# A change to a kernel

A Trainium2 kernel in Tile for eight cores. Each change is traced through the code before it is run; then its result is given, and at the end why.

## The inputs

From the reference program:

~~~python
D_MODEL = 1024
BATCH = 1
SEQ = 1024
DEPTH = 2
N_MIXERS = 2
N_ATTN_LAYERS = (DEPTH + 1) // 2
N_POOL_LAYERS = DEPTH // 2
GRID_W = 64
EPS = 1e-6
HEAD_DIM = 64
N_HEADS = D_MODEL // HEAD_DIM
N_KV_HEADS = 4
GQA_GROUP = N_HEADS // N_KV_HEADS
Q_BLOCK = 128
ROPE_THETA = 10000.0
ROPE_PAIRS = HEAD_DIM // 4
QKV_DIM = (N_HEADS + 2 * N_KV_HEADS) * HEAD_DIM
POOL_WINDOWS = (2, 4, 8, 16)
N_POOL_GROUPS = len(POOL_WINDOWS)
POOL_GROUP_W = D_MODEL // N_POOL_GROUPS
MEM_LEN = 256
X_HEADS = 4
X_HEAD_DIM = D_MODEL // X_HEADS
D_FF = 2816
CONV_W = 3
kernel_name = "hybrid_axial_gqa_pool_encoder"
_drawn_inputs = setup_float32
def setup_float32(seed: int = 0) -> dict:
    key = jax.random.key(0)
    ks = jax.random.split(key, 24)
    f32 = jnp.float32
    def nrm(k, shape, scale):
        return jax.random.normal(k, shape, f32) * scale
    def gain(k, shape):
        return 1.0 + 0.05 * jax.random.normal(k, shape, f32)
    na, nb = N_ATTN_LAYERS, N_POOL_LAYERS
    return {
        "x": nrm(ks[0], (BATCH, SEQ, D_MODEL), 1.0),
        "mem": nrm(ks[1], (BATCH, MEM_LEN, D_MODEL), 1.0),
        "attn_norm": gain(ks[2], (na, D_MODEL)),
        "attn_w_qkv": nrm(ks[3], (na, D_MODEL, QKV_DIM), D_MODEL ** -0.5),
        "attn_q_gain": gain(ks[4], (na, HEAD_DIM)),
        "attn_k_gain": gain(ks[5], (na, HEAD_DIM)),
        "attn_w_o": nrm(ks[6], (na, N_HEADS * HEAD_DIM, D_MODEL), (N_HEADS * HEAD_DIM) ** -0.5),
        "pool_norm": gain(ks[7], (nb, D_MODEL)),
        "pool_w": nrm(ks[8], (nb, N_POOL_GROUPS, POOL_GROUP_W, POOL_GROUP_W), POOL_GROUP_W ** -0.5),
        "pool_scale": gain(ks[9], (nb, D_MODEL)),
        "xattn_norm": gain(ks[10], (DEPTH, D_MODEL)),
        "mem_norm": gain(ks[11], (DEPTH, D_MODEL)),
        "xattn_w_q": nrm(ks[12], (DEPTH, D_MODEL, D_MODEL), D_MODEL ** -0.5),
        "xattn_w_kv": nrm(ks[13], (DEPTH, D_MODEL, 2 * D_MODEL), D_MODEL ** -0.5),
        "xattn_w_o": nrm(ks[14], (DEPTH, D_MODEL, D_MODEL), D_MODEL ** -0.5),
        "ffn_norm": gain(ks[15], (DEPTH, D_MODEL)),
        "ffn_w_up": nrm(ks[16], (DEPTH, D_MODEL, 2 * D_FF), D_MODEL ** -0.5),
        "ffn_conv_w": nrm(ks[17], (DEPTH, CONV_W, 2 * D_FF), CONV_W ** -0.5),
        "ffn_conv_b": nrm(ks[18], (DEPTH, 2 * D_FF), 0.02),
        "ffn_w_down": nrm(ks[19], (DEPTH, D_FF, D_MODEL), D_FF ** -0.5),
        "final_norm": gain(ks[20], (D_MODEL,)),
    }
def setup_float32(seed=0):
    import zlib
    import numpy as np
    out = dict(_drawn_inputs(seed))
    spreads = {}
    factors = {'attn_norm': 8.0,
     'attn_q_gain': 8.0,
     'attn_k_gain': 8.0,
     'xattn_norm': 7.677,
     'mem_norm': 5.33,
     'ffn_conv_b': 9.59,
     'pool_norm': 3.791,
     'pool_scale': 3.934,
     'ffn_norm': 3.691}
    for name, (base, spread) in spreads.items():
        noise = np.random.default_rng([zlib.crc32(name.encode()), seed]).standard_normal(out[name].shape)
        drawn = base * np.exp(spread * noise) if base else spread * noise
        out[name] = __import__('jax').numpy.asarray(drawn.astype(out[name].dtype))
    for name, factor in factors.items():
        out[name] = (out[name] * factor).astype(out[name].dtype)
    return out
def setup_inputs():
    return {k: jnp.asarray(v).astype(jnp.bfloat16) for k, v in setup_float32(0).items()}
~~~

## The kernel

This version passes the check below. Parts that the changes do not touch are left out, as marked.

~~~python
import ml_dtypes
import numpy as np
import concourse.tile as tile
import concourse.bass as bass
from concourse import mybir
from concourse.libnrt import PhysicalAddress, get_dma_mask_from_physical
AF = mybir.ActivationFunctionType
OP = mybir.AluOpType
AX = mybir.AxisListType
BF = mybir.dt.bfloat16
F16 = mybir.dt.float16
F32 = mybir.dt.float32
F32R = mybir.dt.float32r
PSUM = bass.MemoryType.PSUM
GRP = [list(range(8))]
S = 1024
WINS = (2, 4, 8, 16)
def input_shard_spec():
    return {
        "x": (None, ("core_a", "core_b", "hbm"), None),
        "mem": (None, "hbm", None),
        "xattn_w_q": (None, None, ("core_a", "core_b")),
        "xattn_w_o": (None, ("core_a", "core_b"), None),
        "ffn_w_down": (None, "hbm", None),
    }
def _rope_tables():
    t = np.arange(S)
    inv = 10000.0 ** (-np.arange(16, dtype=np.float64) / 16)
    ang = np.stack([(t // 64)[:, None] * inv, (t % 64)[:, None] * inv], 1)
    cs = np.concatenate([np.cos(ang).reshape(S, 32), np.sin(ang).reshape(S, 32)], 1)
    return cs.reshape(8, 128, 64).astype(np.float32)
# ... lines 32 to 56 left out
def kernel(tc, ins, outs):
    nc = tc.nc
    V, A, G, PE = nc.vector, nc.scalar, nc.gpsimd, nc.tensor
    out = outs[0]
    rope_d = nc.inline_tensor(_rope_tables(), name="rope_tab")
    half_d = nc.inline_tensor(_half_tables(), name="half_tab")
    id_d = nc.inline_tensor(np.eye(128, dtype=np.float16), name="id_tab")
    idb_d = nc.inline_tensor(np.eye(128).astype(ml_dtypes.bfloat16), name="idb_tab")
    pid = nc.partition_id()
    from contextlib import ExitStack
    with ExitStack() as ctx:
        pool = lambda name, bufs=1, **kw: ctx.enter_context(tc.tile_pool(name=name, bufs=bufs, **kw))
        cp = pool("const")
        wk = pool("work")
        psum = {}
        psum_cm = tc.tile_pool(name="ps", bufs=1, space=PSUM)
        psum["p"] = psum_cm.__enter__()
        def ps(shape, dt=F32, name="p1"):
            return psum["p"].tile(shape, dt, name=name, tag="p1", bufs=4)
        def ps2(name="p2"):
            return psum["p"].tile([128, 1024], F32, name=name, tag="p2", bufs=2)
        def psa(name):
            return psum["p"].tile([128, 512], F32, name=name, tag="pa", bufs=4)
        fp = pool("ffnw")
        mp = pool("mem")
        early = tc.tile_pool(name="early", bufs=1)
        ep = early.__enter__()
# ... lines 84 to 87 left out
        def after(inst, earlier):
            tc.add_manual_dep(inst.ins, earlier.ins.name,
                              mybir.DependencyInfo(mybir.DependencyClass.NoSync, mybir.DependencyReason.DATA),
                              reason="act table set")
        def switch_table(name, prev=None):
            t = A.preload_act_table_set(name)
            after(t, last_fn[0])
            if prev is not None:
                after(t, prev)
            table[0] = t
        def tabled(inst):
            after(inst, table[0])
            last_fn[0] = inst
            return inst
        xb = cp.tile([128, 1024], BF, name="xb")
        nc.sync.dma_start(out=xb[:], in_=ins["x"][0])
        grow0 = cp.tile([8, 128], BF, name="grow0")
        nc.scalar.dma_start(out=grow0[:], in_=ins["attn_norm"][0].rearrange("(c p) -> c p", p=128))
        idb = cp.tile([128, 128], BF, name="idb")
        nc.scalar.dma_start(out=idb[:], in_=idb_d[:, :])
        rope = cp.tile([128, 64], F32, name="rope")
        nc.sync.dma_start(out=rope[:], in_=rope_d[bass.ds(pid, 1), :, :].rearrange("o p f -> (o p) f"))
        idh = cp.tile([128, 128], F16, name="idh")
        nc.sync.dma_start(out=idh[:], in_=id_d[:, :])
        qkg = cp.tile([128, 128], BF, name="qkg")
        nc.sync.dma_start(out=qkg[:, 0:64], in_=ins["attn_q_gain"][0:1, :].to_broadcast([128, 64]))
        nc.sync.dma_start(out=qkg[:, 64:128], in_=ins["attn_k_gain"][0:1, :].to_broadcast([128, 64]))
        wqkv_v = ins["attn_w_qkv"][0].rearrange("(k p) n -> p k n", p=128)
        wqkv = []
        for i, c0 in enumerate((1024, 0, 512)):
            w_ = ep.tile([128, 8, 512], BF, name=f"wqkv{i}", tag=f"wq{i}")
            for k in (0, 4):
                nc.sync.dma_start(out=w_[:, k:k + 4], in_=wqkv_v[:, k:k + 4, c0:c0 + 512])
            wqkv.append(w_)
        memb = mp.tile([128, 1024], BF, name="memb")
        nc.sync.dma_start(out=memb[:], in_=ins["mem"][0])
        grow = cp.tile([56, 128], BF, name="grow")
        for i, (nm, j) in enumerate([("pool_norm", 0), ("xattn_norm", 0), ("xattn_norm", 1),
                                     ("mem_norm", 0), ("mem_norm", 1), ("ffn_norm", 0), ("ffn_norm", 1)]):
            nc.sync.dma_start(out=grow[i * 8:(i + 1) * 8, :], in_=ins[nm][j].rearrange("(c p) -> c p", p=128))
        half = cp.tile([128, 1032], F16, name="half")
        nc.sync.dma_start(out=half[:], in_=half_d[bass.ds(pid, 1), :, :].rearrange("o p f -> (o p) f"))
        cwt = [cp.tile([88, 128], BF, name=f"cwt{l}") for l in range(2)]
        for l in range(2):
            for t in range(4):
                src = ins["ffn_conv_w"][l, t] if t < 3 else ins["ffn_conv_b"][l]
                src = src.rearrange("(g c p) -> g c p", g=2, p=128)[:, bass.ds(m_idx * 11, 11), :]
                nc.sync.dma_start(out=cwt[l][t * 22:t * 22 + 22, :], in_=src)
        def hold(dma, inst):
            tc.add_manual_dep(dma.ins, inst.ins.name,
                              mybir.DependencyInfo(mybir.DependencyClass.Sync, mybir.DependencyReason.DATA),
                              reason="transfer order")
        xw = []
        def load_xw(l, gate):
            wkk = mp.tile([128, 8, 256], BF, name="xwk")
            hold(nc.sync.dma_start(out=wkk[:], in_=ins["xattn_w_kv"][l].rearrange("(k p) n -> p k n", p=128)[:, :, bass.ds(h_idx * 256, 256)]), gate)
            wvv = mp.tile([128, 8, 256], BF, name="xwv")
            hold(nc.sync.dma_start(out=wvv[:], in_=ins["xattn_w_kv"][l].rearrange("(k p) n -> p k n", p=128)[:, :, bass.ds(h_idx * 256 + 1024, 256)]), gate)
            wq = mp.tile([128, 8, 256], BF, name="xwq")
            hold(nc.sync.dma_start(out=wq[:], in_=ins["xattn_w_q"][l].rearrange("(k p) n -> p k n", p=128)), gate)
            wo_ = mp.tile([128, 2, 1024], BF, name="xwo")
            hold(nc.sync.dma_start(out=wo_[:], in_=ins["xattn_w_o"][l].rearrange("(k p) n -> p k n", p=128)), gate)
            xw.append((wq, wkk, wvv, wo_))
        NB = (3, 3, 3, 2)
        OFF = (0, 3, 6, 9)
# ... lines 153 to 155 left out
        def dma(out, in_, gate):
            d = nc.sync.dma_start(out=out, in_=in_)
            if gate is not None:
                hold(d, gate)
        def load_ffn(l, b, rp, gate=None):
            n = NB[b] * 128
            wg = rp.tile([128, 8, n], BF, name=f"wg{b}")
            dma(out=wg[:], in_=up_v[l][:, :, bass.ds(m_idx * 1408 + OFF[b] * 128, n)], gate=gate)
            wv = rp.tile([128, 8, n], BF, name=f"wv{b}")
            dma(out=wv[:], in_=up_v[l][:, :, bass.ds(m_idx * 1408 + (2816 + OFF[b] * 128), n)], gate=gate)
            ffw[l, b] = (wg, wv)
            if l == 0:
                load_wd(l, b, rp, gate)
        wds = {}
        def load_wd(l, b, rp, gate=None):
            wd = rp.tile([128, NB[b], 1024], BF, name=f"wd{b}")
            dma(out=wd[:], in_=dn_v[l][:, OFF[b]:OFF[b] + NB[b], :], gate=gate)
            wds[l, b] = wd
        def late_consts(gate):
            fing = cp.tile([128, 1024], BF, name="fing")
            hold(nc.sync.dma_start(out=fing[:], in_=ins["final_norm"][:].unsqueeze(0).to_broadcast([128, 1024])), gate)
            pscl = ep.tile([128, 1024], BF, name="pscl", tag="e2a")
            hold(nc.sync.dma_start(out=pscl[:], in_=ins["pool_scale"][0:1, :].to_broadcast([128, 1024])), gate)
            pw = ep.tile([128, 8, 256], BF, name="pw")
            hold(nc.sync.dma_start(out=pw[:], in_=ins["pool_w"][0].rearrange("g (k p) n -> p (g k) n", p=128)), gate)
            pws = cp.tile([128, 8, 256], F16, name="pws")
            pscl_v = pscl[:].rearrange("p (g n) -> p g n", g=4)
            for k in range(2):
                G.tensor_tensor(pws[:].rearrange("p (g k) n -> p g k n", k=2)[:, :, k, :],
                                pw[:].rearrange("p (g k) n -> p g k n", k=2)[:, :, k, :], pscl_v, op=OP.mult)
            return fing, pws
        epsb = cp.tile([128, 2], F32, name="epsb")
        V.memset(epsb[:, 0:1], 1e-6)
        V.memset(epsb[:, 1:2], 64e-6)
        ga = cp.tile([128, 8], F32, name="ga")
        pt = ps([128, 8], BF)
        PE.transpose(pt[:], grow0[:], idb[0:8, 0:8])
        V.tensor_copy(ga[:], pt[:])
        gains = {}
        def load_gains():
            gT = cp.tile([128, 56], F32, name="gT")
            pt = ps([128, 56], BF)
            PE.transpose(pt[:], grow[:], idb[0:56, 0:56])
            V.tensor_copy(gT[:], pt[:])
            for i, nm in enumerate(["pool", "x0", "x1", "m0", "m1", "f0", "f1"]):
                gains[nm] = gT[:, i * 8:(i + 1) * 8]
        def rstd_of(src, n, name):
            sq = wk.tile([128, 1024], BF, name="sq")
            ss = wk.tile([128, 1], F32, name="ss", bufs=2)
            A.activation(sq[:], src, AF.Square, accum_out=ss[:])
            ln = wk.tile([128, 1], F32, name="ln", bufs=2)
            tabled(A.activation(ln[:], ss[:], AF.Ln, bias=epsb[:, 0:1], scale=1.0 / n))
            r = wk.tile([128, 1], F32, name="rs", bufs=2)
            tabled(A.activation(r[:], ln[:], AF.Exp, scale=-0.5))
            return r
        def normed(src, name="h16"):
            sq = wk.tile([128, 1024], BF, name="sq")
            ss = wk.tile([128, 3], F32, name="ss2", bufs=2)
            for n in range(2):
                A.activation(sq[:, n * 512:(n + 1) * 512], src[:, n * 512:(n + 1) * 512], AF.Square, accum_out=ss[:, n:n + 1])
            V.tensor_tensor(ss[:, 2:3], ss[:, 0:1], ss[:, 1:2], op=OP.add)
            ln = wk.tile([128, 1], F32, name="ln", bufs=2)
            tabled(A.activation(ln[:], ss[:, 2:3], AF.Ln, bias=epsb[:, 0:1], scale=1.0 / 1024))
            r = wk.tile([128, 1], F32, name="rs", bufs=2)
            tabled(A.activation(r[:], ln[:], AF.Exp, scale=-0.5))
            h = wk.tile([128, 1024], F16, name=name)
            V.tensor_scalar(h[:, 0:512], src[:, 0:512], r[:], None, op0=OP.mult)
            A.activation(h[:, 512:1024], src[:, 512:1024], AF.Copy, scale=r[:])
            return h
        def add_x(px):
            for n in range(2):
                sl = slice(n * 512, (n + 1) * 512)
                V.tensor_tensor(x32[:, sl], px[n][:], x32[:, sl], op=OP.add)
        def transposed(h, gain, dst, off=0):
            for hf in range(2):
                pt = ps([128, 4, 128], F16)
                for c in range(4):
                    PE.transpose(pt[:, c, :], h[:, (hf * 4 + c) * 128:(hf * 4 + c + 1) * 128], idh[:])
                d = dst[:, hf * 4:hf * 4 + 4, off:off + 128]
                if gain is None:
                    if hf == 0:
                        V.tensor_copy(d, pt[:])
                    else:
                        A.copy(d, pt[:])
                elif hf == 0:
                    V.tensor_tensor(d, pt[:], gain[:, 0:4].unsqueeze(2).to_broadcast([128, 4, 128]), op=OP.mult)
                else:
                    for c in range(4):
                        last_copy[0] = A.activation(dst[:, 4 + c, off:off + 128], pt[:, c, :], AF.Copy, scale=gain[:, 4 + c:5 + c])
        ptx = [ps([128, 4, 128], BF) for _ in range(2)]
        hhT = ep.tile([128, 8, 128], F16, name="hhT", tag="e2c")
        hlT = ep.tile([128, 8, 128], F16, name="hlT", tag="e2a")
# ... lines 248 to 254 left out
        idf = cp.tile([128, 128], F32, name="idf")
        V.tensor_copy(idf[:], idh[:])
        rt = {}
        for i, nm in enumerate("qk"):
# ... lines 259 to 261 left out
            t_ = ep.tile([128, 4, 2, 16], F32, name=f"rt{nm}")
# ... lines 263 to 265 left out
        sq0 = wk.tile([128, 1024], BF, name="sq")
        ss0 = wk.tile([128, 1], F32, name="ss0")
        A.activation(sq0[:], xb[:], AF.Square, accum_out=ss0[:])
        ln0 = wk.tile([128, 1], F32, name="ln0")
        tabled(A.activation(ln0[:], ss0[:], AF.Ln, bias=epsb[:, 0:1], scale=1.0 / 1024))
        r0 = wk.tile([128, 1], F32, name="r0")
        tabled(A.activation(r0[:], ln0[:], AF.Exp, scale=-0.5))
        r2 = wk.tile([128, 1], F32, name="r2")
        tabled(A.activation(r2[:], ln0[:], AF.Exp, scale=-1.0))
        lnr = wk.tile([128, 2], F32, name="lnr")
        V.tensor_scalar(lnr[:, 0:1], ln0[:], -0.5, None, op0=OP.mult)
        V.tensor_scalar(lnr[:, 1:2], ln0[:], -0.5, float(np.log(8.0)), op0=OP.mult, op1=OP.add)
        pkv = ps([128, 512])
# ... lines 279 to 282 left out
        pq = [ps2(f"pq{n}") for n in range(2)]
        def q_proj(n):
            for hx in (hhT, hlT):
                for k in range(8):
                    PE.matmul(pq[n][:, 0:512], hx[:, k], wqkv[1 + n][:, k],
                              start=(hx is hhT and k == 0), stop=(hx is hlT and k == 7))
        def rope_apply(src, H, nm, dst):
            sq = ep.tile([128, H, 64], F32, name="sqh" + nm)
            A.activation(sq[:], src, AF.Square)
            ss = ep.tile([128, H], F32, name="ssh" + nm)
            V.tensor_reduce(ss[:], sq[:], axis=AX.X, op=OP.add)
            ln = ep.tile([128, H], F32, name="lnh" + nm)
            tabled(A.activation(ln[:], ss[:], AF.Ln, bias=epsb[:, 1:2], scale=r2[:]))
            r = ep.tile([128, H], F32, name="rsh" + nm)
            b = 0 if nm == "q" else 1
            tabled(A.activation(r[:], ln[:], AF.Exp, scale=-0.5, bias=lnr[:, b:b + 1]))
            xs = src.rearrange("p h (a t f) -> p (h a) t f", a=2, t=2)
            x1, x2 = xs[:, :, 0, :], xs[:, :, 1, :]
            tb = lambda j: rt[nm][:, j].unsqueeze(1).to_broadcast([128, H, 2, 16])
            f = lambda ap: ap.rearrange("p (h a) f -> p h a f", a=2)
            t1, t2, t3, t4 = [ep.tile([128, 8, 2, 16], F32, name=f"r{i}{nm}", tag=f"r{i}")[:, 0:H] for i in range(4)]
            o = ep.tile([128, 8, 2, 2, 16], F32, name="ro" + nm, tag="ro")[:, 0:H]
            V.tensor_tensor(t1, f(x1), tb(0), op=OP.mult)
            V.tensor_tensor(t2, f(x2), tb(3), op=OP.mult)
            V.tensor_tensor(t3, f(x2), tb(2), op=OP.mult)
            V.tensor_tensor(t4, f(x1), tb(1), op=OP.mult)
            V.tensor_tensor(o[:, :, :, 0, :], t1, t2, op=OP.subtract)
            V.tensor_tensor(o[:, :, :, 1, :], t3, t4, op=OP.add)
            return V.tensor_tensor(dst, o.rearrange("p h a t f -> p h (a t f)"),
                                   r[:].unsqueeze(2).to_broadcast([128, H, 64]), op=OP.mult)
        vmine = cp.tile([128, 4, 65], F16, name="vmine")
        V.memset(vmine[:], 1.0)
        A.activation(vmine[:, :, 0:64], pkv[:, 256:512].rearrange("p (g d) -> p g d", g=4), AF.Copy, scale=r0[:])
        k16 = ep.tile([128, 4, 64], F32, name="k16")
        q_proj(0)
        rope_apply(pkv[:, 0:256].rearrange("p (g d) -> p g d", g=4), 4, "k", k16[:])
        ktm = ep.tile([64, 4, 128], F32R, name="ktm")
        pt = ps([64, 4, 128])
        for g in range(4):
            PE.transpose(pt[:, g, :], k16[:, g, :], idf[:])
        V.tensor_copy(ktm[:], pt[:])
        q_proj(1)
        KT = ep.tile([128, 8, 512], F32R, name="KT")
        Vall = ep.tile([128, 8, 260], F16, name="Vall")
        G.memset(KT[64:128].bitcast(F32), 1.0)
        with tc.collective(replica_groups=GRP, shared_outs=[KT[0:64], Vall[:]], sems=1) as cc:
            (sem,) = cc.sems
            i2 = cc.remote_dma_broadcast_einops(Vall[:], vmine[:].rearrange("p g f -> p (g f)"), remote_sem=sem, repeat="R p f -> S p R f")
            i1 = cc.remote_dma_broadcast_einops(KT[0:64], ktm[:].rearrange("p g f -> p (g f)"), remote_sem=sem, repeat="R p f -> S p R f")
            cc.wait_inc(sem, i1 + i2, acquire=[KT[0:64], Vall[:]])
        q16 = ep.tile([128, 16, 65], F32, name="q16", tag="e4")
        for n in range(2):
            rq = rope_apply(pq[n][:, 0:512].rearrange("p (h d) -> p h d", h=8), 8, "q", q16[:, n * 8:n * 8 + 8, 0:64])
            if n == 0:
                load_xw(0, rq)
        G.memset(q16[:, :, 64:65], 0.0)
        qa = ep.tile([128, 16, 128], F32R, name="qa")
        G.memset(qa[64:128].bitcast(F32), 0.0)
        for g in range(4):
            pt = ps([64, 4, 128])
            for h in range(4):
                PE.transpose(pt[:, h, :], q16[:, g * 4 + h, 0:64], idf[:])
            A.copy(qa[0:64, g * 4:g * 4 + 4, :], pt[:])
        load_gains()
        cw = cp.tile([128, 2, 88], F32, name="cw")
        for l in range(2):
            pt = ps([128, 88], BF)
            PE.transpose(pt[:], cwt[l][:], idb[0:88, 0:88])
            V.tensor_copy(cw[:, l, :], pt[:])
        rm = rstd_of(memb[:], 1024, "m")
        hm = mp.tile([128, 1024], F16, name="hm")
        V.tensor_scalar(hm[:], memb[:], rm[:], None, op0=OP.mult)
        AB = cp.tile([128, 2, 8, 1024], F16, name="AB")
        mem_out = {}
        def mem_side(l):
            wq, wkk, wvv, wo_ = xw[l]
            res = mem_out[l] = []
            mT = mp.tile([128, 8, 128], F16, name="mT")
            transposed(hm, gains[f"m{l}"], mT)
            yield
            kT = mp.tile([128, 2, 128], F16, name="xkT")
            vT = mp.tile([128, 2, 128], F16, name="xvT")
            for w_, d_ in ((wkk, kT), (wvv, vT)):
                pt = ps([128, 2, 128])
                for b in range(2):
                    for k in range(8):
                        PE.matmul(pt[:, b, :], w_[:, k, b * 128:(b + 1) * 128], mT[:, k, :], start=(k == 0), stop=(k == 7))
                V.tensor_copy(d_[:], pt[:])
            yield
            wqT = mp.tile([128, 2, 1024], BF, name="wqT")
            for b in range(2):
                pt = ps([128, 1024], BF)
                for k in range(8):
                    PE.transpose(pt[:, k * 128:(k + 1) * 128], wq[:, k, b * 128:(b + 1) * 128], idb[:])
                A.copy(wqT[:, b, 0:512], pt[:, 0:512])
                V.tensor_copy(wqT[:, b, 512:1024], pt[:, 512:1024])
            yield
            am = cp.tile([128, 8, 128], F16, name=f"am{l}")
            for hf in range(2):
                pt = ps([128, 4, 128])
                for c in range(4):
                    for b in range(2):
                        PE.matmul(pt[:, c, :], wqT[:, b, (hf * 4 + c) * 128:(hf * 4 + c + 1) * 128], kT[:, b, :],
                                  start=(b == 0), stop=(b == 1))
                V.scalar_tensor_tensor(am[:, hf * 4:hf * 4 + 4, :], pt[:], 1.0 / 16,
                                       gains[f"x{l}"][:, hf * 4:hf * 4 + 4].unsqueeze(2).to_broadcast([128, 4, 128]),
                                       op0=OP.mult, op1=OP.mult)
            yield
            bm = cp.tile([128, 1024], F16, name=f"bm{l}")
            for n in range(2):
                pt = ps([128, 512])
                for b in range(2):
                    PE.matmul(pt[:], vT[:, b, :], wo_[:, b, n * 512:(n + 1) * 512], start=(b == 0), stop=(b == 1))
                A.copy(bm[:, n * 512:(n + 1) * 512], pt[:])
            res.extend((am, bm))
            yield
        def send_ab(cc, sem, am, bm):
            i1 = cc.remote_dma_broadcast_einops(AB[:, 0].rearrange("p c (R m) -> p c R m", m=128), am[:],
                                                remote_sem=sem, repeat="R p c m -> S p c R m")
            i2 = cc.remote_dma_broadcast_einops(AB[:, 1], bm[:], remote_sem=sem, repeat="R p f -> S p R f")
            cc.wait_inc(sem, i1 + i2, acquire=[AB[:]])
        for _ in mem_side(0):
            pass
        with tc.collective(replica_groups=GRP, shared_outs=[AB[:]], sems=1) as cc:
            send_ab(cc, cc.sems[0], *mem_out[0])
        wo_v = ins["attn_w_o"][0].rearrange("(k p) n -> p k n", p=128)
        wo = []
        for n in range(2):
            w_ = ep.tile([128, 8, 512], BF, name=f"wo{n}", tag=f"wq{n}")
            nc.sync.dma_start(out=w_[:], in_=wo_v[:, :, n * 512:(n + 1) * 512])
            wo.append(w_)
        KTv = KT[:].rearrange("p R (g f) -> p R g f", g=4)
        Vv = Vall[:].rearrange("p R (g d) -> p R g d", g=4)
        o16s = []
        def wo_part(gg):
            oT = wk.tile([128, 2, 128], F16, name=f"oT{gg}")
            pt = ps([128, 2, 128], F16)
            for c in range(2):
                PE.transpose(pt[:, c, :], o16s[gg][:, c * 128:(c + 1) * 128], idh[:])
            V.tensor_copy(oT[:], pt[:])
            for n in range(2):
                for c in range(2):
                    PE.matmul(px[n], oT[:, c], wo[n][:, gg * 2 + c], start=(gg == 0 and c == 0), stop=(gg == 3 and c == 1))
        for g in range(4):
            for h in range(4):
                pS = ps2("pS")
                for n in range(2):
                    PE.matmul(pS[:, n * 512:(n + 1) * 512], qa[:, g * 4 + h, :], KTv[:, n * 4:n * 4 + 4, g, :], start=True, stop=True)
                V.tensor_reduce(q16[:, g * 4 + h, 64:65], pS[:], axis=AX.X, op=OP.max, negate=True)
            pt = ps([65, 4, 128])
            for h in range(4):
                PE.transpose(pt[:, h, :], q16[:, g * 4 + h, :], idf[:])
            V.tensor_copy(qa[64:65, g * 4:g * 4 + 4, :], pt[64:65])
            if g == 3:
                px = [ps2(f"px{n}")[:, 0:512] for n in range(2)]
                for gg in range(3):
                    wo_part(gg)
            PT = ep.tile([128, 8, 512], F16, name="PT")
            for R in range(8):
                pt = ps([128, 512])
                PE.matmul(pt[:], KTv[:, R, g, :], qa[:, g * 4:g * 4 + 4, :], start=True, stop=True)
                ex = A.activation(PT[:, R, :], pt[:], AF.Exp)
                if g == 1 and R == 0:
                    load_xw(1, ex)
                    load_ffn(0, 0, fp, ex)
                    fing, pws = late_consts(ex)
            po = ps([128, 4, 65])
            for h in range(4):
                for R in range(8):
                    PE.matmul(po[:, h, :], PT[:, R, h * 128:(h + 1) * 128], Vv[:, R, g, :], start=(R == 0), stop=(R == 7))
            rc = wk.tile([128, 4], F32, name="rc", bufs=2)
            V.reciprocal(rc[:], po[:, :, 64])
            o16 = ep.tile([128, 256], F16, name="o16", bufs=4)
            o16s.append(o16)
            V.tensor_tensor(o16[:].rearrange("p (h d) -> p h d", h=4), po[:, :, 0:64],
                            rc[:].unsqueeze(2).to_broadcast([128, 4, 64]), op=OP.mult)
        wo_part(3)
        mem1 = mem_side(1)
        next(mem1)
        x32 = cp.tile([128, 1024], F32, name="x32")
        for n in range(2):
            sl = slice(n * 512, (n + 1) * 512)
            V.tensor_tensor(x32[:, sl], px[n], xb[:, sl], op=OP.add)
        psum_cm.__exit__(None, None, None)
        psum["p"] = pool("ps2", space=PSUM)
        early.__exit__(None, None, None)
        lp = pool("late")
        fw = pool("ffnwork")
        for l in range(2):
            for b in range(4):
                if (l, b) != (0, 0):
                    load_ffn(l, b, fp if b == 0 else lp)
        def xattn(fill=None):
            h = normed(x32[:])
            hT = wk.tile([128, 8, 128], F16, name="hT")
            transposed(h, None, hT)
            pSs = [psa(f"pS{n}") for n in range(2)]
            for n in range(2):
                for k in range(8):
                    PE.matmul(pSs[n][:], hT[:, k], AB[:, 0, k, n * 512:(n + 1) * 512], start=(k == 0), stop=(k == 7))
            if fill:
                next(fill)
                next(fill)
            nm = wk.tile([128, 4], F32, name="nm")
            P = wk.tile([128, 4, 256], F16, name="P")
            sm = wk.tile([128, 4], F32, name="sm")
            rc = wk.tile([128, 4], F32, name="rcx")
            dg = wk.tile([128, 4, 128], F16, name="dg")
            PTx = []
            for n in range(2):
                V.tensor_reduce(nm[:, n * 2:n * 2 + 2], pSs[n][:].rearrange("p (h m) -> p h m", h=2),
                                axis=AX.X, op=OP.max, negate=True)
                for h4 in (n * 2, n * 2 + 1):
                    A.activation(P[:, h4], pSs[n][:, (h4 % 2) * 256:(h4 % 2 + 1) * 256], AF.Exp, bias=nm[:, h4:h4 + 1], accum_out=sm[:, h4:h4 + 1])
                    V.reciprocal(rc[:, h4:h4 + 1], sm[:, h4:h4 + 1])
                    V.tensor_scalar(dg[:, h4], idh[:], rc[:, h4:h4 + 1], None, op0=OP.mult)
                pt = ps([128, 4, 128])
                for c in range(4):
                    h4, mc = n * 2 + c // 2, c % 2
                    PE.matmul(pt[:, c, :], P[:, h4, mc * 128:(mc + 1) * 128], dg[:, h4], start=True, stop=True)
                PTx.append(wk.tile([128, 4, 128], F16, name=f"PTx{n}"))
                if n == 0:
                    V.tensor_copy(PTx[0][:], pt[:])
                else:
                    A.copy(PTx[1][:], pt[:])
            if fill:
                next(fill)
            px = [psa(f"px{n}") for n in range(2)]
            for n in range(2):
                for k in range(8):
                    PE.matmul(px[n][:], PTx[k // 4][:, k % 4], AB[:, 1, k, n * 512:(n + 1) * 512], start=(k == 0), stop=(k == 7))
            if fill:
                next(fill)
            add_x(px)
        def to_partner(cc, dst, src, sem, dst2=None, src2=None):
            for arm in tc.SwitchCoreId([mybir.EngineType.Pool], n=128):
                pa = PhysicalAddress.from_phys(arm.pa.phys ^ 1)
                for d, s_ in ((dst, src), (dst2, src2)):
                    if d is not None:
                        cc.remote_dma(d, s_, remote_sem=sem, pid=pa.pnc, routing_id=pa.rid,
                                      dma_engine_mask=get_dma_mask_from_physical(arm.pa.phys, arm.pa.phys ^ 1))
        def ffn(l, fill=()):
            h = normed(x32[:])
            hal = fw.tile([16, 1024], F16, name="hal")
            hTp = fw.tile([128, 8, 128], F16, name="hTp")
            rx = fw.tile([128, 1024], F16, name="rx")
            gain = gains[f"f{l}"]
            with tc.collective(replica_groups=GRP, shared_outs=[hal[:], hTp[:], rx[:]] + ([AB[:]] if l == 0 else []), sems=4) as cc:
                s0, s1, s2, s3 = cc.sems
                i1 = cc.remote_dma_broadcast_einops(hal[:], h[0::127], remote_sem=s0, repeat="R p f -> S (R p) f")
                hTo = wk.tile([128, 8, 128], F16, name="hT")
                transposed(h, gain, hTo)
# ... lines 535 to 537 left out
                to_partner(cc, hTp[:], hTo[:], s1)
                cc.wait_inc(s0, i1, acquire=[hal[:]])
                cc.wait_inc(s1, 16, acquire=[hTp[:]])
                HT = fw.tile([128, 8, 2, 130], F16, name="HT")
                G.tensor_copy(HT[:, :, 0, 1:129], hTo[:])
# ... lines 543 to 552 left out
                def down(j, i, n):
                    y, wd, r = ys[j]
                    PE.matmul(acc[i][n][:], y[:, i, :], wd[:, r, n * 512:(n + 1) * 512],
                              start=(j == 0), stop=(j == 10 and i == 1))
                for j in range(11):
# ... lines 558 to 560 left out
                    for i, w_ in enumerate((wg, wv)):
# ... lines 562 to 565 left out
                        t0 = fw.tile([128, 2, 128], F32, name=f"t0{i}", bufs=2)
                        A.activation(t0[:], pu[:, :, 1:129], AF.Identity, bias=cw[:, l, 66 + m:67 + m], scale=cw[:, l, 22 + m:23 + m])
                        t1 = fw.tile([128, 2, 128], F32, name=f"t1{i}", bufs=2)
                        V.scalar_tensor_tensor(t1[:], pu[:, :, 0:128], cw[:, l, m:m + 1], t0[:], op0=OP.mult, op1=OP.add)
                        t2 = fw.tile([128, 2, 128], F32, name=f"t2{i}", bufs=2)
                        V.scalar_tensor_tensor(t2[:], pu[:, :, 2:130], cw[:, l, 44 + m:45 + m], t1[:], op0=OP.mult, op1=OP.add)
                        ts.append(t2)
                    sg = fw.tile([128, 2, 128], F32, name="sg", bufs=2)
                    tabled(A.activation(sg[:], ts[0][:], AF.Silu))
                    y = fw.tile([128, 2, 128], BF, name="y", bufs=11)
# ... lines 576 to 580 left out
                tx = [fw.tile([128, 512], F16, name=f"tx{n}") for n in range(2)]
# ... lines 582 to 588 left out
                for n in range(2):
                    for j in range(11):
                        down(j, 0, n)
                cc.wait_inc(s2, 32, acquire=[rx[:]])
                for n in range(2):
                    PE.matmul(acc[0][n][:], idh[:], rx[:, n * 512:(n + 1) * 512], start=False, stop=True)
                add_x(acc[0])
        def poolmix():
            h = normed(x32[:])
            hal = wk.tile([128, 1024], F16, name="phal", tag="big")
            with tc.collective(replica_groups=GRP, shared_outs=[hal[:]], sems=1) as cc:
                (sem,) = cc.sems
                i1 = cc.remote_dma_broadcast_einops(hal[0:64], h[0:8], remote_sem=sem, repeat="R p f -> S (R p) f")
                i2 = cc.remote_dma_broadcast_einops(hal[64:128], h[120:128], remote_sem=sem, repeat="R p f -> S (R p) f")
                cc.wait_inc(sem, i1 + i2, acquire=[hal[:]])
            mTs = []
            for hf in range(2):
                mTs.append(wk.tile([128, 4, 128], F16, name=f"PTx{hf}"))
                pt = ps([128, 4, 128])
                for c in range(4):
                    cc_ = hf * 4 + c
                    g = cc_ // 2
                    PE.matmul(pt[:, c, :], h[:, cc_ * 128:(cc_ + 1) * 128], half[:, g * 128:(g + 1) * 128], start=True, stop=False)
                    PE.matmul(pt[:, c, :], hal[:, cc_ * 128:(cc_ + 1) * 128], half[:, 512 + g * 128:512 + (g + 1) * 128], start=False, stop=True)
                V.tensor_tensor(mTs[hf][:], pt[:],
                                gains["pool"][:, hf * 4:hf * 4 + 4].unsqueeze(2).to_broadcast([128, 4, 128]), op=OP.mult)
            px = [psa(f"px{n}") for n in range(2)]
            for g in range(4):
                for k in range(2):
                    PE.matmul(px[g // 2][:, (g % 2) * 256:(g % 2 + 1) * 256], mTs[g // 2][:, (g % 2) * 2 + k, :], pws[:, g * 2 + k, :], start=(k == 0), stop=(k == 1))
            add_x(px)
        xattn(mem1)
        ffn(0, mem1)
        poolmix()
        for b in range(4):
            load_wd(1, b, fp if b == 0 else lp)
        xattn()
        ffn(1)
        r = rstd_of(x32[:], 1024, "f")
        of = wk.tile([128, 1024], BF, name="of", tag="big")
        V.scalar_tensor_tensor(of[:], x32[:], r[:], fing[:], op0=OP.mult, op1=OP.mult)
        fin = AB[:, 0].bitcast(BF)
        with tc.collective(replica_groups=GRP, shared_outs=[fin], sems=1) as cc:
            (sem,) = cc.sems
            i1 = cc.remote_dma_broadcast_einops(fin, of[:], remote_sem=sem, repeat="R p f -> S p R f")
            cc.wait_inc(sem, i1, acquire=[fin])
        nc.sync.dma_start(out=out[0].rearrange("(r p) f -> p r f", p=128), in_=fin)
~~~

## The check

Each version is built for the chip and then run in the instruction-level simulator with its race detector on. The run must end, and the outputs must be finite and agree with the reference within bounds. A version can fail by a data race, a semaphore race, a deadlock, NaN or inf, wrong values, a read of memory that it has not written, or a refusal by the build. The simulator fills memory that was never written with NaN and refuses most reads of bytes that still belong to an earlier tile. Tile gives a tile its slot at its first write; tiles of one tag take their slots in the order in which the code first writes them, while other ready work may be reordered; a deadlock over slots is found when the kernel is built.

## Change 1, to the kernel above

~~~diff
--- before.py
+++ after.py
@@ -3,7 +3,7 @@
 import concourse.tile as tile
 import concourse.bass as bass
 from concourse import mybir
-from concourse.libnrt import PhysicalAddress, get_dma_mask_from_physical
+from concourse.libnrt import PhysicalAddress, get_dma_mask_from_physical, logical_to_physical_core_id
 AF = mybir.ActivationFunctionType
 OP = mybir.AluOpType
 AX = mybir.AxisListType
@@ -105,13 +105,6 @@
         nc.scalar.dma_start(out=grow0[:], in_=ins["attn_norm"][0].rearrange("(c p) -> c p", p=128))
         idb = cp.tile([128, 128], BF, name="idb")
         nc.scalar.dma_start(out=idb[:], in_=idb_d[:, :])
-        rope = cp.tile([128, 64], F32, name="rope")
-        nc.sync.dma_start(out=rope[:], in_=rope_d[bass.ds(pid, 1), :, :].rearrange("o p f -> (o p) f"))
-        idh = cp.tile([128, 128], F16, name="idh")
-        nc.sync.dma_start(out=idh[:], in_=id_d[:, :])
-        qkg = cp.tile([128, 128], BF, name="qkg")
-        nc.sync.dma_start(out=qkg[:, 0:64], in_=ins["attn_q_gain"][0:1, :].to_broadcast([128, 64]))
-        nc.sync.dma_start(out=qkg[:, 64:128], in_=ins["attn_k_gain"][0:1, :].to_broadcast([128, 64]))
         wqkv_v = ins["attn_w_qkv"][0].rearrange("(k p) n -> p k n", p=128)
         wqkv = []
         for i, c0 in enumerate((1024, 0, 512)):
@@ -119,6 +112,14 @@
             for k in (0, 4):
                 nc.sync.dma_start(out=w_[:, k:k + 4], in_=wqkv_v[:, k:k + 4, c0:c0 + 512])
             wqkv.append(w_)
+            if i == 0:
+                rope = cp.tile([128, 64], F32, name="rope")
+                nc.sync.dma_start(out=rope[:], in_=rope_d[bass.ds(pid, 1), :, :].rearrange("o p f -> (o p) f"))
+                idh = cp.tile([128, 128], F16, name="idh")
+                nc.sync.dma_start(out=idh[:], in_=id_d[:, :])
+                qkg = cp.tile([128, 128], BF, name="qkg")
+                nc.sync.dma_start(out=qkg[:, 0:64], in_=ins["attn_q_gain"][0:1, :].to_broadcast([128, 64]))
+                nc.sync.dma_start(out=qkg[:, 64:128], in_=ins["attn_k_gain"][0:1, :].to_broadcast([128, 64]))
         memb = mp.tile([128, 1024], BF, name="memb")
         nc.sync.dma_start(out=memb[:], in_=ins["mem"][0])
         grow = cp.tile([56, 128], BF, name="grow")
@@ -208,7 +209,7 @@
             r = wk.tile([128, 1], F32, name="rs", bufs=2)
             tabled(A.activation(r[:], ln[:], AF.Exp, scale=-0.5))
             return r
-        def normed(src, name="h16"):
+        def rstd(src):
             sq = wk.tile([128, 1024], BF, name="sq")
             ss = wk.tile([128, 3], F32, name="ss2", bufs=2)
             for n in range(2):
@@ -218,6 +219,9 @@
             tabled(A.activation(ln[:], ss[:, 2:3], AF.Ln, bias=epsb[:, 0:1], scale=1.0 / 1024))
             r = wk.tile([128, 1], F32, name="rs", bufs=2)
             tabled(A.activation(r[:], ln[:], AF.Exp, scale=-0.5))
+            return r
+        def normed(src, name="h16"):
+            r = rstd(src)
             h = wk.tile([128, 1024], F16, name=name)
             V.tensor_scalar(h[:, 0:512], src[:, 0:512], r[:], None, op0=OP.mult)
             A.activation(h[:, 512:1024], src[:, 512:1024], AF.Copy, scale=r[:])
@@ -225,7 +229,8 @@
         def add_x(px):
             for n in range(2):
                 sl = slice(n * 512, (n + 1) * 512)
-                V.tensor_tensor(x32[:, sl], px[n][:], x32[:, sl], op=OP.add)
+                a = V.tensor_tensor(x32[:, sl], px[n][:], x32[:, sl], op=OP.add)
+            return a
         def transposed(h, gain, dst, off=0):
             for hf in range(2):
                 pt = ps([128, 4, 128], F16)
@@ -308,14 +313,17 @@
             V.tensor_tensor(t4, f(x1), tb(1), op=OP.mult)
             V.tensor_tensor(o[:, :, :, 0, :], t1, t2, op=OP.subtract)
             V.tensor_tensor(o[:, :, :, 1, :], t3, t4, op=OP.add)
-            return V.tensor_tensor(dst, o.rearrange("p h a t f -> p h (a t f)"),
-                                   r[:].unsqueeze(2).to_broadcast([128, H, 64]), op=OP.mult)
+            o = o.rearrange("p h a t f -> p h (a t f)")
+            for i, d in enumerate(dst):
+                sl = slice(i * 4, i * 4 + 4)
+                res = V.tensor_tensor(d, o[:, sl], r[:, sl].unsqueeze(2).to_broadcast([128, 4, 64]), op=OP.mult)
+            return res
         vmine = cp.tile([128, 4, 65], F16, name="vmine")
         V.memset(vmine[:], 1.0)
         A.activation(vmine[:, :, 0:64], pkv[:, 256:512].rearrange("p (g d) -> p g d", g=4), AF.Copy, scale=r0[:])
         k16 = ep.tile([128, 4, 64], F32, name="k16")
         q_proj(0)
-        rope_apply(pkv[:, 0:256].rearrange("p (g d) -> p g d", g=4), 4, "k", k16[:])
+        rope_apply(pkv[:, 0:256].rearrange("p (g d) -> p g d", g=4), 4, "k", [k16[:]])
         ktm = ep.tile([64, 4, 128], F32R, name="ktm")
         pt = ps([64, 4, 128])
         for g in range(4):
@@ -330,19 +338,16 @@
             i2 = cc.remote_dma_broadcast_einops(Vall[:], vmine[:].rearrange("p g f -> p (g f)"), remote_sem=sem, repeat="R p f -> S p R f")
             i1 = cc.remote_dma_broadcast_einops(KT[0:64], ktm[:].rearrange("p g f -> p (g f)"), remote_sem=sem, repeat="R p f -> S p R f")
             cc.wait_inc(sem, i1 + i2, acquire=[KT[0:64], Vall[:]])
-        q16 = ep.tile([128, 16, 65], F32, name="q16", tag="e4")
+        q16 = [ep.tile([128, 4, 65], F32, name=f"q16{g}") for g in range(4)]
+        qa = [ep.tile([128, 4, 128], F32R, name=f"qa{g}") for g in range(4)]
+        for g in range(4):
+            G.memset(q16[g][:, :, 64:65], 0.0)
+            G.memset(qa[g][64:128].bitcast(F32), 0.0)
         for n in range(2):
-            rq = rope_apply(pq[n][:, 0:512].rearrange("p (h d) -> p h d", h=8), 8, "q", q16[:, n * 8:n * 8 + 8, 0:64])
+            rq = rope_apply(pq[n][:, 0:512].rearrange("p (h d) -> p h d", h=8), 8, "q",
+                            [q16[n * 2 + i][:, :, 0:64] for i in range(2)])
             if n == 0:
                 load_xw(0, rq)
-        G.memset(q16[:, :, 64:65], 0.0)
-        qa = ep.tile([128, 16, 128], F32R, name="qa")
-        G.memset(qa[64:128].bitcast(F32), 0.0)
-        for g in range(4):
-            pt = ps([64, 4, 128])
-            for h in range(4):
-                PE.transpose(pt[:, h, :], q16[:, g * 4 + h, 0:64], idf[:])
-            A.copy(qa[0:64, g * 4:g * 4 + 4, :], pt[:])
         load_gains()
         cw = cp.tile([128, 2, 88], F32, name="cw")
         for l in range(2):
@@ -401,16 +406,6 @@
                                                 remote_sem=sem, repeat="R p c m -> S p c R m")
             i2 = cc.remote_dma_broadcast_einops(AB[:, 1], bm[:], remote_sem=sem, repeat="R p f -> S p R f")
             cc.wait_inc(sem, i1 + i2, acquire=[AB[:]])
-        for _ in mem_side(0):
-            pass
-        with tc.collective(replica_groups=GRP, shared_outs=[AB[:]], sems=1) as cc:
-            send_ab(cc, cc.sems[0], *mem_out[0])
-        wo_v = ins["attn_w_o"][0].rearrange("(k p) n -> p k n", p=128)
-        wo = []
-        for n in range(2):
-            w_ = ep.tile([128, 8, 512], BF, name=f"wo{n}", tag=f"wq{n}")
-            nc.sync.dma_start(out=w_[:], in_=wo_v[:, :, n * 512:(n + 1) * 512])
-            wo.append(w_)
         KTv = KT[:].rearrange("p R (g f) -> p R g f", g=4)
         Vv = Vall[:].rearrange("p R (g d) -> p R g d", g=4)
         o16s = []
@@ -423,29 +418,32 @@
             for n in range(2):
                 for c in range(2):
                     PE.matmul(px[n], oT[:, c], wo[n][:, gg * 2 + c], start=(gg == 0 and c == 0), stop=(gg == 3 and c == 1))
-        for g in range(4):
+        wo_v = ins["attn_w_o"][0].rearrange("(k p) n -> p k n", p=128)
+        wo = []
+        for n in range(2):
+            w_ = ep.tile([128, 8, 512], BF, name=f"wo{n}", tag=f"wq{n}")
+            nc.sync.dma_start(out=w_[:], in_=wo_v[:, :, n * 512:(n + 1) * 512])
+            wo.append(w_)
+        def pass1(g):
+            pt = ps([64, 4, 128])
+            for h in range(4):
+                PE.transpose(pt[:, h, :], q16[g][:, h, 0:64], idf[:])
+            A.copy(qa[g][0:64], pt[:])
             for h in range(4):
                 pS = ps2("pS")
                 for n in range(2):
-                    PE.matmul(pS[:, n * 512:(n + 1) * 512], qa[:, g * 4 + h, :], KTv[:, n * 4:n * 4 + 4, g, :], start=True, stop=True)
-                V.tensor_reduce(q16[:, g * 4 + h, 64:65], pS[:], axis=AX.X, op=OP.max, negate=True)
+                    PE.matmul(pS[:, n * 512:(n + 1) * 512], qa[g][:, h, :], KTv[:, n * 4:n * 4 + 4, g, :], start=True, stop=True)
+                V.tensor_reduce(q16[g][:, h, 64:65], pS[:], axis=AX.X, op=OP.max, negate=True)
             pt = ps([65, 4, 128])
             for h in range(4):
-                PE.transpose(pt[:, h, :], q16[:, g * 4 + h, :], idf[:])
-            V.tensor_copy(qa[64:65, g * 4:g * 4 + 4, :], pt[64:65])
-            if g == 3:
-                px = [ps2(f"px{n}")[:, 0:512] for n in range(2)]
-                for gg in range(3):
-                    wo_part(gg)
+                PE.transpose(pt[:, h, :], q16[g][:, h, :], idf[:])
+            A.copy(qa[g][64:65], pt[64:65])
+        def pass2(g):
             PT = ep.tile([128, 8, 512], F16, name="PT")
             for R in range(8):
                 pt = ps([128, 512])
-                PE.matmul(pt[:], KTv[:, R, g, :], qa[:, g * 4:g * 4 + 4, :], start=True, stop=True)
+                PE.matmul(pt[:], KTv[:, R, g, :], qa[g][:], start=True, stop=True)
                 ex = A.activation(PT[:, R, :], pt[:], AF.Exp)
-                if g == 1 and R == 0:
-                    load_xw(1, ex)
-                    load_ffn(0, 0, fp, ex)
-                    fing, pws = late_consts(ex)
             po = ps([128, 4, 65])
             for h in range(4):
                 for R in range(8):
@@ -456,8 +454,31 @@
             o16s.append(o16)
             V.tensor_tensor(o16[:].rearrange("p (h d) -> p h d", h=4), po[:, :, 0:64],
                             rc[:].unsqueeze(2).to_broadcast([128, 4, 64]), op=OP.mult)
+            return ex
+        mem0 = mem_side(0)
+        pass1(0)
+        next(mem0)
+        next(mem0)
+        pass1(1)
+        for _ in mem0:
+            pass
+        with tc.collective(replica_groups=GRP, shared_outs=[AB[:]], sems=1) as cc:
+            send_ab(cc, cc.sems[0], *mem_out[0])
+        ex = pass2(0)
+        load_xw(1, ex)
+        load_ffn(0, 0, fp, ex)
+        fing, pws = late_consts(ex)
+        pass1(2)
+        pass2(1)
+        pass1(3)
+        pass2(2)
+        px = [ps2(f"px{n}")[:, 0:512] for n in range(2)]
+        for gg in range(3):
+            wo_part(gg)
+        pass2(3)
         wo_part(3)
         mem1 = mem_side(1)
+        next(mem1)
         next(mem1)
         x32 = cp.tile([128, 1024], F32, name="x32")
         for n in range(2):
@@ -482,7 +503,6 @@
                     PE.matmul(pSs[n][:], hT[:, k], AB[:, 0, k, n * 512:(n + 1) * 512], start=(k == 0), stop=(k == 7))
             if fill:
                 next(fill)
-                next(fill)
             nm = wk.tile([128, 4], F32, name="nm")
             P = wk.tile([128, 4, 256], F16, name="P")
             sm = wk.tile([128, 4], F32, name="sm")
@@ -511,8 +531,6 @@
             for n in range(2):
                 for k in range(8):
                     PE.matmul(px[n][:], PTx[k // 4][:, k % 4], AB[:, 1, k, n * 512:(n + 1) * 512], start=(k == 0), stop=(k == 7))
-            if fill:
-                next(fill)
             add_x(px)
         def to_partner(cc, dst, src, sem, dst2=None, src2=None):
             for arm in tc.SwitchCoreId([mybir.EngineType.Pool], n=128):
@@ -616,20 +634,40 @@
             for g in range(4):
                 for k in range(2):
                     PE.matmul(px[g // 2][:, (g % 2) * 256:(g % 2 + 1) * 256], mTs[g // 2][:, (g % 2) * 2 + k, :], pws[:, g * 2 + k, :], start=(k == 0), stop=(k == 1))
-            add_x(px)
+            return add_x(px)
         xattn(mem1)
         ffn(0, mem1)
-        poolmix()
+        done = poolmix()
         for b in range(4):
-            load_wd(1, b, fp if b == 0 else lp)
+            load_wd(1, b, fp if b == 0 else lp, done)
         xattn()
         ffn(1)
-        r = rstd_of(x32[:], 1024, "f")
-        of = wk.tile([128, 1024], BF, name="of", tag="big")
-        V.scalar_tensor_tensor(of[:], x32[:], r[:], fing[:], op0=OP.mult, op1=OP.mult)
+        r = rstd(x32[:])
+        of = [fw.tile([128, 512], BF, name=f"of{n}") for n in range(2)]
+        for n in range(2):
+            sl = slice(n * 512, (n + 1) * 512)
+            V.scalar_tensor_tensor(of[n][:], x32[:, sl], r[:], fing[:, sl], op0=OP.mult, op1=OP.mult)
         fin = AB[:, 0].bitcast(BF)
-        with tc.collective(replica_groups=GRP, shared_outs=[fin], sems=1) as cc:
-            (sem,) = cc.sems
-            i1 = cc.remote_dma_broadcast_einops(fin, of[:], remote_sem=sem, repeat="R p f -> S p R f")
-            cc.wait_inc(sem, i1, acquire=[fin])
-        nc.sync.dma_start(out=out[0].rearrange("(r p) f -> p r f", p=128), in_=fin)
+        with tc.collective(replica_groups=GRP, shared_outs=[fin], sems=2) as cc:
+            for arm in tc.SwitchCoreId([mybir.EngineType.Pool], n=512):
+                rank = arm.logical % 8
+                phys = lambda r: logical_to_physical_core_id(arm.logical - rank + r, arm.node_id_4, trn_type="TRN2")
+                if rank:
+                    dst = phys(0)
+                    pa = PhysicalAddress.from_phys(dst)
+                    for n in range(2):
+                        cc.remote_dma(fin[:, rank, n * 512:(n + 1) * 512], of[n][:], remote_sem=cc.sems[n], pid=pa.pnc,
+                                      routing_id=pa.rid, dma_engine_mask=get_dma_mask_from_physical(arm.pa.phys, dst))
+                else:
+                    cc.wait_entry_barrier(synchronizes=[])
+                    inc = sum(bin(get_dma_mask_from_physical(phys(r), phys(0))).count("1") for r in range(1, 8))
+                    for n in range(2):
+                        cc.wait_inc(cc.sems[n], inc, acquire=[fin[:, 1:8, n * 512:(n + 1) * 512]])
+        ov = out[0].rearrange("(r p) f -> p r f", p=128)
+        with tc.If(pid == 0):
+            for n in range(2):
+                sl = slice(n * 512, (n + 1) * 512)
+                nc.scalar.dma_start(out=ov[:, 0, sl], in_=of[n][:])
+            for n in range(2):
+                sl = slice(n * 512, (n + 1) * 512)
+                nc.sync.dma_start(out=ov[:, 1:8, sl], in_=fin[:, 1:8, sl])
~~~

### Trace

1. The hunks, in order.
 - The import gains `logical_to_physical_core_id`.
 - The `rope`, `idh` and `qkg` loads move behind the first `wqkv` pair on the SP queue.
 - `normed` is split into `rstd` plus scaling; `add_x` returns its last instruction.
 - `rope_apply` takes a list of destinations of 4 heads each.
 - `q16` and `qa` become four tiles each in `ep`; tag `e4` goes; the Pool memsets move ahead of the rope calls.
 - The attention loop is split into `pass1`/`pass2`, interleaved with `mem0`; the `wo` loads, the AB exchange and the `px` allocation move.
 - `mem1` is advanced twice before `xattn`, and twice inside it.
 - `load_wd(1, ...)` gets the gate `done`.
 - The last collective becomes a gather to rank 0 with two semaphores, and only `pid == 0` stores.

2. The moved loads. `idh` is first read by `V.tensor_copy(idf[:], idh[:])`. `rope` and `qkg` serve the rope tables of the left-out lines around `rt{nm}`, which come after every load. The loop runs `i == 0` once, so each tile exists under its old name. Closed.

3. `rope_apply`. For "k", H is 4 and `dst` has one entry: `o[:, 0:4]`, `r[:, 0:4]`, `k16[:]` of [128,4,64]. For "q", H is 8: i=0 takes 0:4 into `q16[n*2]`, i=1 takes 4:8 into `q16[n*2+1]`. With n=1 that gives tiles 2 and 3, so all sixteen heads are written. The returned `res` is a Vector instruction, and `load_xw(0, rq)` uses it as a gate as before.

4. Rows and columns of `q16` and `qa`. Does a read meet unwritten bytes? The memset fills column 64 of each `q16[g]` and rows 64..127 of each `qa[g]` with 0. In `pass1`, `A.copy(qa[g][0:64], pt[:])` fills rows 0..63 before the score matmuls. Row 64 is then 0 against the ones of `KT[64:128]`, so scores are plain. `tensor_reduce(..., negate=True)` puts -max into column 64 for h=0..3, the [65,4,128] transpose carries it to partition 64, and `A.copy(qa[g][64:65], pt[64:65])` installs it for `pass2`. ScalarE may read PSUM and write SBUF, and both sides start at partition 64. Every byte has its writer.

5. PSUM tags. `p1` has 4 single-bank slots, `p2` has 2 slots of two banks: 4 + 4 = 8 banks. In `p2` the order is pq0, pq1, then sixteen `pS`, then px0, px1. pq0 and pq1 are freed by the rope reads. Could `px` block a later `pS`? The calls are pass1(0), pass1(1), pass2(0), pass1(2), pass2(1), pass1(3), pass2(2), then `px`. pass2(3) allocates only `p1` tiles, and `wo_part` allocates only a `p1` tile beside writing `px`, so no `pS` follows. Each `p1` tile is evacuated before its slot must come round. No cycle.

6. Order of `o16s` and `px`. `wo_part(0..2)` run after pass2(0..2) appended entries 0, 1, 2; `wo_part(3)` runs after pass2(3). The first matmul has `start` at gg=0, c=0, the last `stop` at gg=3, c=1. Four `o16` buffers cover four groups.

7. SP queue and slot reuse. `wo0` and `wo1` take tags wq0 and wq1, whose old tiles are read by the kv projection and `q_proj(0)`, both earlier. `load_xw(1, ex)` replaces xwq/xwk/xwv/xwo after `mem_side(0)` is exhausted, and `ex` is pass2(0)'s R=7 Exp, which needs none of those transfers. `load_wd(1, b, ..., done)` waits for the second add of `poolmix`, which depends on no later SP transfer. No loop of waits arises.

8. The generator. `mem_side` has five yields: mT, kT/vT, wqT, am, bm. `mem0`: one `next`, one `next`, then the loop finishes it before `send_ab(cc, cc.sems[0], *mem_out[0])`. `mem1`: two nexts before x32, one and one in `xattn`, so `am1` exists and `bm1` remains for `ffn(0, mem1)`. Formerly five nexts were spent before `ffn`; is `bm1` built before its send? `def ffn(l, fill=())` is called with an empty tuple in layer 1, which fits an iteration and not a bare `next`. The lines that consume `fill` and send AB are left out, so the placement stays open here.

9. Space. `q16` was 16·65·4 = 4160 bytes; four tiles of 1040, padded to 1056, make 4224. `qa` is 8192 either way. Visible early use: `ep` about 89,472, `fp` 18,432, `mem` 27,648, `const` about 59,424, `work` about 15,936, in sum near 210,912. The Trainium skill's SBUF page leaves about 208 KiB = 212,992. Growth on printed tiles is 64 bytes. A hidden sharer of `e4` would add up to 4 KiB; none is printed, and the total cannot be completed from printed lines. `of0` and `of1` add 2048 bytes in `ffnwork`, opened after `early` has gone.

10. The gather, addresses. `fin` is [128,8,1024] BF16. Rank 1 writes `fin[:, 1, 0:512]` and `[512:1024]`, rank 7 writes index 7; `of[n]` is [128,512] BF16, so shapes match. Rank 0's own rows come from `of[n]` to `ov[:, 0, sl]`, and `fin[:, 1:8, sl]` covers the rest. Index 0 of `fin` is neither sent nor read.

11. The gather, counts. Each semaphore n receives one transfer from each of ranks 1..7, and rank 0 waits for the sum of the seven mask populations. The masks use the same pair (source, rank 0) as the senders. The wait requires all seven, so no subset can meet it. The Trainium skill's DMA page warns that two transfers sharing a semaphore cannot be told apart below the full count; here only the full count is awaited. `to_partner` waits 16 per transfer, consistent if the partner's mask has 16 bits.

12. Can a remote write land in core 0's AB while `xattn()` of layer 1 still reads it? `fin` is in `shared_outs`, and rank 0, which sends nothing, calls `cc.wait_entry_barrier(synchronizes=[])` explicitly. Before that, `ffn(1)` holds another eight-core collective, traced after the AB reads, whose `cc.wait_inc(s0, i1, ...)` needs every rank's `h`, which follows `add_x` of `xattn`. Core 0's AB matmuls are thus finished before the senders reach their final rows.

13. Stores. Only `pid == 0` writes `out`. Formerly every core wrote all of it with equal values. All 1024 rows are written by core 0: index 0 on the ACT queue, 1..7 on SP, disjoint. Whether the check reads other cores' copies is not printed.

14. Weighing. No printed line shows a race, cycle, unwritten read or wrong index. The riskiest new access is the remote write into `fin`, closed by the entry barrier and by `ffn(1)`'s all-core exchange. Residual doubts are the hidden `fill` consumer, a hidden `e4` sharer, and the single-core store. The forecast is a pass.

Verdict before the run: it passes the check (chance of passing: 69 in 100).

### Result

The version passed the check.

## Why change 1 passed

A near version deadlocked:

~~~text
concourse.bass_interp.DeadlockException: Deadlock detected!
 Core 0 deadlocked waiting for Sem104 (collective_3_88), sem=96 is_ge 128 in instruction I-11161
 Core 0 deadlocked waiting for Sem97 (barrier_Pool_Activation_PE_DVE_SP_release), sem=0 is_ge 1 in instruction I-8435
~~~

From that version to this one:

~~~diff
--- before.py
+++ after.py
@@ -652,6 +652,7 @@
             for arm in tc.SwitchCoreId([mybir.EngineType.Pool], n=512):
                 rank = arm.logical % 8
+                phys = lambda r: logical_to_physical_core_id(arm.logical - rank + r, arm.node_id_4, trn_type="TRN2")
                 if rank:
-                    dst = logical_to_physical_core_id(arm.logical - rank, arm.node_id_4, trn_type="TRN2")
+                    dst = phys(0)
                     pa = PhysicalAddress.from_phys(dst)
                     for n in range(2):
@@ -660,6 +661,7 @@
                 else:
                     cc.wait_entry_barrier(synchronizes=[])
+                    inc = sum(bin(get_dma_mask_from_physical(phys(r), phys(0))).count("1") for r in range(1, 8))
                     for n in range(2):
-                        cc.wait_inc(cc.sems[n], 7 * 16, acquire=[fin[:, 1:8, n * 512:(n + 1) * 512]])
+                        cc.wait_inc(cc.sems[n], inc, acquire=[fin[:, 1:8, n * 512:(n + 1) * 512]])
         ov = out[0].rearrange("(r p) f -> p r f", p=128)
         with tc.If(pid == 0):
~~~

The place most easily broken is the count announced in the `else:` arm of the last gather. Ranks 1 to 7 push into `fin` on the engines chosen by `get_dma_mask_from_physical(arm.pa.phys, dst)`. Rank 0's total must therefore be the sum of those masks' set bits: `inc = sum(bin(get_dma_mask_from_physical(phys(r), phys(0))).count("1") for r in range(1, 8))`.

The near version announced `7 * 16`, or 112, and nothing else that counts differs. Its message stops at sem=96 against 128. Since 128 − 112 = 16, the slot likely carried 16 from an earlier collective, leaving 96 − 16 = 80 from the gather, 32 short. Some masks thus likely have fewer than 16 bits; the per-rank split is not printed.

Here `cc.wait_inc` declares the count and itself holds no engine. The wait falls on the later access to the acquired bytes, here the SP store of `fin[:, 1:8, sl]` on core 0. The barrier line in the message is likely the consequence.

The deciding rule comes from the code and the message: the announced total must equal what the senders' masks deliver. The Trainium skill says of ordinary DMAs that HWDGE makes up the missing increments to 16; the message shows no such filling for these remote transfers.

On a chip. No chip run of this version is shown, and a pass in the simulator leaves that open.

The trace in hindsight. The forecast was right. Step 11 decided it: it compared both sides and found "The masks use the same pair (source, rank 0) as the senders", which is exactly what the near version lacked. Its remark on `to_partner`, "consistent if the partner's mask has 16 bits", was a condition left open and is not the gather's case.

The sums of step 9 recount to 210,912 bytes.

Step 8 rested on the left-out `fill` consumer in `ffn`, and step 12 partly on left-out reads of `hal`. The pass settles three doubts for the check: the `fill` consumer, a possible `e4` sharer and the store by core 0 alone.

To carry over. When a broadcast is replaced by point-to-point remote sends with a computed `dma_engine_mask`, check that the receiver's announced count is summed from the same masks as the senders use, not taken as 16 per sender.
